# A change to a kernel

A Trainium2 kernel in raw Bass. Each change is traced through the code before it is run; then its result is given, and at the end why.

## The inputs

From the reference program:

~~~python
D_MODEL = 1024
BATCH = 1
SEQ = 512
DEPTH = 2
CHUNK = 64
Q_BLOCK = 128
EPS = 1e-6
NEG_INF = -1e30
MLA_HEADS = 8
QK_NOPE = 64
QK_ROPE = 32
V_HEAD = 64
Q_LORA = 256
KV_LORA = 128
ROPE_THETA = 10000.0
MLA_WIDTH = MLA_HEADS * V_HEAD
POOL_WINDOWS = (2, 4, 8, 16)
POOL_GROUPS = 4
POOL_GROUP_DIM = 64
POOL_WIDTH = POOL_GROUPS * POOL_GROUP_DIM
POOL_MAX_WIN = 16
SGU_BLOCK = 128
SGU_GROUPS = 4
SGU_GROUP_DIM = 64
SGU_WIDTH = SGU_GROUPS * SGU_GROUP_DIM
CONV_K = 3
CONV_WIDTH = 256
N_BRANCH = 4
D_FF = ((8 * D_MODEL + 3 * 256 - 1) // (3 * 256)) * 256
IN_SIZES = (Q_LORA, KV_LORA, QK_ROPE, POOL_WIDTH, SGU_WIDTH, SGU_WIDTH,
            CONV_WIDTH, CONV_WIDTH, CONV_WIDTH, N_BRANCH * D_MODEL)
IN_WIDTH = sum(IN_SIZES)
N_A = DEPTH // 2
N_B = DEPTH - N_A
LEFT_CHUNKS = 8
BAND = (LEFT_CHUNKS + 1) * CHUNK
PAD = LEFT_CHUNKS * CHUNK
D_RNN = D_MODEL
LRU_BLOCKS = 8
LRU_BW = D_RNN // LRU_BLOCKS
CONV_W = 4
LRU_C = 8.0
N_HEADS = 16
HEAD_DIM = D_MODEL // N_HEADS
def setup_inputs(seed=0):
    out = dict(first_inputs(seed))
    for name, value in second_inputs(seed + 1).items():
        if name != "x":
            out[name + "_2"] = value
    return out
def setup_inputs(seed=0):
    import zlib
    import numpy as np
    out = dict(_drawn_inputs(seed))
    spreads = {}
    factors = {'g_cq': 6.738,
     'g_ckv': 4.102,
     'a_norm_2': 4.298,
     'a_conv_b_2': 3.94,
     'a_b_gate_2': 8.0,
     'kv_norm_2': 8.0,
     'k_norm_2': 8.0,
     'b_norm_2': 8.0,
     'b_q_norm_2': 8.0,
     'b_rel_bias_2': 8.0}
    for name, (base, spread) in spreads.items():
        noise = np.random.default_rng([zlib.crc32(name.encode()), seed]).standard_normal(out[name].shape)
        drawn = base * np.exp(spread * noise) if base else spread * noise
        out[name] = __import__('jax').numpy.asarray(drawn.astype(out[name].dtype))
    for name, factor in factors.items():
        out[name] = (out[name] * factor).astype(out[name].dtype)
    return out
~~~

## The kernel

This version passes the check below. Parts that the changes do not touch are left out, as marked.

~~~python
import concourse.bass as bass
from concourse import mybir
from contextlib import ExitStack
F32 = mybir.dt.float32
F32R = mybir.dt.float32r
ALU = mybir.AluOpType
ACT = mybir.ActivationFunctionType
AX = mybir.AxisListType
P = 128
S = 512
# ... lines 11 to 16 stand in the diff
UNIT = 8 * P
WSLOTS = 4
AHEAD = 2
L1 = 2
H1, NOPE, ROPE, VH = 8, 64, 32, 64
QK = NOPE + ROPE
# ... lines 23 to 26 left out
U_LAYER = U_IN + U_SLOTS + U_YA + U_OUT + U_FFN
QK0, UV1 = 14, 16
N_OUT1, N_PART = 2 + 4 + 9 * H1 - 2 + DT, 1 + 3 * H1 - 1 + U_YA
H2, HD2 = 16, 64
QUARTERS = 4
U_AIN, U_AGATE, U_AOUT = 16, 2, DT
U_MLP = QUARTERS * 2 * DT
U_K, U_V, U_Q, U_O = DT, 8, DT, DT
U_SECOND = U_AIN + U_AGATE + U_AOUT + U_MLP + U_K + U_V + U_Q + U_O + U_MLP
NU = L1 * U_LAYER + U_SECOND
# ... lines 37 to 43 left out
VCOL, NV = {}, 0
# ... lines 45 to 47 left out
NORMS = {}
# ... lines 49 to 53 left out
    NORMS[_n] = (len(NORMS), _base, _pbase, _t, _pe)
# ... lines 55 to 58 left out
SPLIT, SRC, _at, _src = {}, {}, 0, 0
# ... lines 60 to 64 left out
    SPLIT[_n], SRC[_n] = _at, _src
    _at += _t
    _src += _t * _v
XDONE = {"post_mix0": 0, "post_ffn0": 8, "post_mix1": 16, "post_ffn1": 24, "a_out": 32, "mlp0": 40, "b_out": 48, "mlp1": 56}
def build(nc, xT, w_all, vecs, cossin, win_fix, pool_w, sgu_wT, sgu_b, sgu_g, bias2, outT):
    base = (nc.sbuf_base + 31) // 32 * 32
    place = [base]
    def at(name, shape, dt, offset):
        return nc.alloc_sbuf_tensor_at(name, shape, dt, offset=offset)
    def room(nbytes):
        o = place[0]
        place[0] += (nbytes + 31) // 32 * 32
        assert place[0] <= nc.sbuf_usable_end, place[0]
        return o
    KB = 1024
    X = at("X", [P, DT, S], F32, room(16 * KB))
    w_hi = at("w_hi", [P, WSLOTS, UNIT], F32R, room(WSLOTS * 4 * KB))
    ow = room(WSLOTS * 4 * KB)
    w_raw = at("w_raw", [P, WSLOTS, UNIT], F32, ow)
    w_lo = at("w_lo", [P, WSLOTS, UNIT], F32R, ow)
# ... lines 85 to 91 stand in the diff
    K1 = at("K1", [P, DT, S], F32, o1 + 16 * KB)
    Mp = at("Mp", [P, DT, S], F32, o1)
    G0 = at("G0", [P, DT, S], F32, o1 + 16 * KB)
    M_hi = at("M_hi", [P, DT, S], F32R, o1)
    M_lo = at("M_lo", [P, DT, S], F32R, o1 + 16 * KB)
# ... lines 97 to 103 left out
    o3 = room(30 * KB)
# ... lines 105 to 111 left out
    probs = at("probs", [P, 1280], F32, o3 + 12 * KB)
# ... lines 113 to 115 left out
    Kh = at("Kh", [P, S], F32, room(2 * KB))
    Dn = at("Dn", [P, DT, S], F32, o3)
    recp = at("recp", [P, DT, 520], F32, o3)
    lru_t = at("lru_t", [P, DT, S], F32, o3)
    lru_u = at("lru_u", [P, S], F32, o3 + 20 * KB)
# ... lines 121 to 128 stand in the diff
    ACC = at("ACC", [P, S], F32, og)
    SQ = at("SQ", [P, 2, S], F32, og + 2 * KB)
    G = at("G", [P, 3, S], F32, og)
    XS = at("XS", [P, 2, S], F32, room(4 * KB))
    V = at("V", [P, NV], F32, room(NV * 4))
    CS = at("CS", [P, S], F32, room(2 * KB))
# ... lines 135 to 142 stand in the diff
    sgub = at("sgub", [P, 2, P], F32, oy + 2 * KB)
# ... lines 144 to 149 stand in the diff
        ps = ctx.enter_context(nc.psum_tensor("ps", [P, 8, S], F32))
        def sem(n):
            return ctx.enter_context(nc.semaphore(n))
        w_loaded = [sem(f"w_loaded{i}") for i in range(WSLOTS)]
        w_hi_ready, w_lo_ready, w_used, unit_out = sem("w_hi_ready"), sem("w_lo_ready"), sem("w_used"), sem("unit_out")
        consts_loaded, consts_made = sem("consts_loaded"), sem("consts_made")
        x_loaded = [sem(f"x_loaded{k}") for k in range(DT)]
        tables_loaded = sem("tables_loaded")
# ... lines 158 to 164 stand in the diff
        hi_ready = sem("hi_ready")
        lo_ready = sem("lo_ready")
        chain = sem("chain")
        a_chain = sem("a_chain")
        part_mm, out_free = sem("part_mm"), sem("out_free")
        br_mm, br_act, br_vec = sem("br_mm"), sem("br_act"), sem("br_vec")
        s_ready, max_ready, exp_done, s_free = sem("s_ready"), sem("max_ready"), sem("exp_done"), sem("s_free")
        p_ready, t_done, pt_a, pt_v, pv_done = sem("p_ready"), sem("t_done"), sem("pt_a"), sem("pt_v"), sem("pv_done")
        sig_done = sem("sig_done")
# ... lines 174 to 180 stand in the diff
            return V[:, VCOL[name] + k:VCOL[name] + k + n]
        def f(ap):
            return ap.bitcast(F32)
# ... lines 184 to 189 stand in the diff
                        ffn=u + U_IN + U_SLOTS + U_YA + U_OUT)
        def a_unit(j):
            return j if j < QK0 else QK0 + 1 if j == 14 else UV1 + 1
# ... lines 193 to 207 left out
        UK = UM0 + U_MLP
        UVV = UK + U_K
        UQ = UVV + U_V
        UO = UQ + U_Q
# ... lines 212 to 232 left out
        def _(eng):
            made = [0]
            def make(ins):
                made[0] += 1
                ins.then_inc(consts_made, 1)
                eng.wait_ge(consts_made, made[0])
            make(eng.memset(ident[:], 0.0))
            make(eng.affine_select(out=ident[:], in_=ident[:], compare_op=ALU.not_equal, fill=1.0, base=0,
                                   pattern=[[-1, P]], channel_multiplier=1))
            make(eng.memset(ones[:], 1.0))
# ... lines 243 to 262 stand in the diff
                if isinstance(u, int) and u >= NU:
                    return
                act.wait_ge(w_loaded[c % WSLOTS], (u - (c % WSLOTS)) * (16 // WSLOTS) + 16)
# ... lines 266 to 272 stand in the diff
                        act.wait_ge(x_loaded[k], 16)
                    else:
                        act.wait_ge(ready[0], ready[1] + k + 1)
                    if on_pe:
                        if k >= 2:
                            act.wait_ge(sq_summed, pb // 8 * 7 + k - 1)
                        nc.scalar.activation(SQ[:, k % 2, :], src(k), ACT.Square).then_inc(sqp_ready, 1)
                    else:
                        if b + k >= 2:
                            act.wait_ge(sq_added, b + k - 1)
                        nc.scalar.activation(SQ[:, (b + k) % 2, :], src(k), ACT.Square).then_inc(sq_ready, 1)
                    if split:
                        nc.scalar.activation(dst(k), src(k), ACT.Copy, scale=v(name, k)).then_inc(hi_ready, 1)
                if meanwhile:
                    meanwhile()
# ... lines 288 to 293 stand in the diff
                for k in range(t):
                    act.wait_ge(src_ready, SRC[name] + k + 1)
# ... lines 296 to 326 stand in the diff
                    act.wait_ge(src_ready, SRC[f"conv{l}"] + k + 1)
                    nc.scalar.activation(Y_hi[:, 8 + k, :], XS[:, k, :], ACT.Copy).then_inc(hi_ready, 1)
            def gate(l, h, b):
                dst = G[:, b - 1, :] if b else G0[:, h, :]
                act.wait_ge(g_lin, l * 4 * DT + 4 * h + (b or 4))
                nc.scalar.activation(dst, dst, ACT.Sigmoid).then_inc(sig_done, 1)
            def slot(l, h):
# ... lines 334 to 340 left out
                off = 0
                for j in range(4):
                    w = P * (j + 1)
                    i = nc.scalar.activation(probs[:, off:off + w], score(j, 0, w), ACT.Exp, bias=st[:, g % 2, j:j + 1],
                                             scale=QK ** -0.5, accum_out=st[:, g % 2, 4 + j:5 + j])
# ... lines 346 to 477 left out
            def mlp(n, U0):
                norm(f"mlp{n}", lambda k: X[:, k, :], (x_done, XDONE["a_out" if n == 0 else "b_out"]), D, True, H_dst)
                def quarter(i):
                    for j in range(8):
                        u = i * 16 + (U0 + j)
                        tick(u, U0 + j)
                        act.wait_ge(w_used, u + 1)
                        nc.scalar.activation(fa[:, j % 2, :], ps[:, (U0 + j) % 4, :], ACT.Relu).then_inc(f_act, 1)
                        act.wait_ge(src_ready, i * 8 + (SRC[f"mlp{n}"] + j + 1))
                        nc.scalar.activation(Y_hi[:, j, :], XS[:, j % 2, :], ACT.Copy).then_inc(hi_ready, 1)
                    for m in range(8):
                        tick(i * 16 + (U0 + 8 + m), U0 + 8 + m)
                with act.Fori(0, QUARTERS - 1) as i:
# ... lines 491 to 518 stand in the diff
        def _(pe):
            MM = nc.tensor.matmul
            def three(out, wh, wl, xh, xl, start, stop):
                MM(out, wh, xh, start=start, stop=False)
                MM(out, wh, xl, start=False, stop=False)
                return MM(out, wl, xh, start=False, stop=stop)
            def unit(u, c, out, xh, xl, tiles, free, ready=None, squares=None, step=1, made=lo_ready):
                pe.wait_ge(w_lo_ready, u + 1)
                if free is not None:
                    pe.wait_ge(unit_out, free)
                s = c % WSLOTS
                for k in range(tiles):
                    if squares:
                        squares(k)
                    if ready is not None:
                        pe.wait_ge(made, ready + (step * (k + 1)))
                    m = three(out, w_hi[:, s, k * P:(k + 1) * P], w_lo[:, s, k * P:(k + 1) * P], xh(k), xl(k), k == 0, k == tiles - 1)
                m.then_inc(w_used, 1)
# ... lines 537 to 542 left out
            def square_sum(name):
                n, b, pb, t, on_pe = NORMS[name]
                def one(k):
                    if k == 0:
                        pe.wait_ge(std_ready, n)
                    pe.wait_ge(sqp_ready, pb + k + 1)
                    MM(ps[:, 7, :], ones[:], SQ[:, k % 2, :], start=k == 0, stop=k == t - 1).then_inc(sq_summed if k < t - 1 else ssum_ready, 1)
                return one
            def norm(name):
                n, b, pb, t, on_pe = NORMS[name]
                if on_pe:
                    for k in range(t):
                        square_sum(name)(k)
                    return
                pe.wait_ge(sq_added, b + t)
                if n:
                    pe.wait_ge(std_ready, n)
# ... lines 560 to 571 stand in the diff
                for i in range(4):
                    n = S - i * P
# ... lines 574 to 609 stand in the diff
            def project(l, u, o):
                pe.wait_ge(w_lo_ready, u + 1)
                s = u % WSLOTS
                for out, c, tiles, free in ((o, 0, (0, 1), o), (o + 1, 2 * P, (2,), o + 1)):
                    if o:
                        freed(l, free)
                    for n, k in enumerate(tiles):
                        c0 = c + n * P
                        m = three(ps[:, bank(out), :], w_hi[:, s, c0:c0 + P], w_lo[:, s, c0:c0 + P], C_hi[:, k, :], C_lo[:, k, :], n == 0, n == len(tiles) - 1)
                    m.then_inc(w_used if c else part_mm, 1)
            def slot(l, h):
                U, O, g = slot_units(l, h), slot_outs(h), l * H1 + h
                s0 = N_OUT1 * l
                if h:
                    pe.wait_ge(out_free, s0 + O["g"][1] - 1)
                    pe.wait_ge(pt_a, g)
                    pe.wait_ge(pt_v, g)
                else:
                    pe.wait_ge(unit_out, first_units(l)["slots"])
                for j in range(4):
                    m = MM(score(j, 0, P * (j + 1)), Qh[:, j * P:(j + 1) * P], Kh[:, 0:P * (j + 1)], start=True, stop=True)
                m.then_inc(s_ready, 1)
                def gate(b):
                    freed(l, O["g"][b])
                    unit(U["g"][b], U["g"][b], ps[:, bank(O["g"][b]), :], Hh, Hl, 8, None)
# ... lines 635 to 641 stand in the diff
                    pe.wait_ge(lo_ready, SPLIT[f"conv{l}"] + 2)
                for y in range(3):
                    freed(l, O["y"][y])
                    for n in range(2):
                        c0 = (2 * y + n) * P
                        m = three(ps[:, bank(O["y"][y]), :], w_hi[:, u % 4, c0:c0 + P], w_lo[:, u % 4, c0:c0 + P],
                                  Y_hi[:, 4 + 2 * y + n, :], Y_lo[:, 4 + 2 * y + n, :], n == 0, n == 1)
                    m.then_inc(w_used if y == 2 else part_mm, 1)
# ... lines 650 to 657 left out
            def attended(l):
                for q in range(U_YA):
                    u = first_units(l)["ya"] + q
                    pe.wait_ge(w_lo_ready, u + 1)
                    for e in range(2):
                        o = YA0 + 2 * q + e
                        freed(l, o)
                        for k in range(4):
                            if q == 0 and e == 0:
                                pe.wait_ge(lo_ready, SPLIT[f"att{l}"] + 2 * (k + 1))
# ... lines 668 to 674 stand in the diff
                unit(w0, w0, ps[:, w0 % 4, :], Hh, Hl, 8, w0 - 3 if l else None, SPLIT[f"pre_mix{l}"], square_sum(f"pre_mix{l}") if l else None)
                if l == 0:
                    norm("pre_mix0")
                gemm(w0 + 1, 4, Hh, Hl)
# ... lines 679 to 742 left out
            for u in (UG, UG + 1):
# ... lines 744 to 749 left out
                for q in range(4):
                    n = 4 * (u - UG) + q
                    pe.wait_ge(lo_ready, SPLIT["rec"] + n + 1)
                    for e in range(2):
                        c0 = (2 * q + e) * P
# ... lines 755 to 760 left out
            def mlp(n, U0):
                norm(f"mlp{n}")
                with pe.Fori(0, QUARTERS) as i:
                    for j in range(8):
                        unit(i * 16 + (U0 + j), U0 + j, ps[:, (U0 + j) % 4, :], Hh, Hl, 8, i * 16 + (U0 + j - 3),
                             None if j else SPLIT[f"mlp_in{n}"])
                    for m in range(8):
# ... lines 768 to 809 stand in the diff
            gemm(UO + 1, DT - 1, Yh, Yl)
            mlp(1, UM1)
        @block.vector
        def _(dve):
            VE = nc.vector
            links = [0]
            def link(ins):
                links[0] += 1
                ins.then_inc(chain, 1)
                dve.wait_ge(chain, links[0])
            def looped(n, per, body):
                base = links[0]
# ... lines 822 to 832 left out
            def add_squares(name, k):
                n, b, pb, t, on_pe = NORMS[name]
                dve.wait_ge(sq_ready, b + k + 1)
                if k == 0:
                    i = VE.tensor_copy(ACC[:], SQ[:, (b + k) % 2, :])
                else:
                    i = VE.tensor_tensor(ACC[:], ACC[:], SQ[:, (b + k) % 2, :], ALU.add)
                i.then_inc(sq_added, 1)
                dve.wait_ge(sq_added, b + k + 1)
# ... lines 842 to 849 left out
            def x_lo(split, gain, k):
                lo_gain(split, k, X[:, k, :], v(gain, k), H_hi[:, k, :], H_lo[:, k, :])
            def norm_x(name, split):
                for k in range(DT):
                    add_squares(name, k)
                    x_lo(split, name, k)
                link(root(name, RS[:]))
# ... lines 857 to 868 left out
            def scaled_out(u, dst):
                dve.wait_ge(w_used, u + 1)
                VE.tensor_tensor(dst, ps[:, u % 4, :], RS[:], ALU.mult).then_inc(unit_out, 1)
                dve.wait_ge(unit_out, u + 1)
            def copy_out(u, dst):
# ... lines 874 to 917 stand in the diff
            def shares(g, pr):
                dve.wait_ge(exp_done, g + 1)
                link(VE.reciprocal(st[:, g % 2, 12:16], st[:, g % 2, 4:8]))
                off = 0
                for j in range(4):
                    w = P * (j + 1)
                    o = pr[:, off:off + w]
                    i = VE.tensor_scalar(o, o, st[:, g % 2, 12 + j:13 + j], None, ALU.mult)
                    if j < 3:
                        link(i)
                    off += w
                i.then_inc(p_ready, 1)
                dve.wait_ge(p_ready, g + 1)
# ... lines 931 to 997 left out
                def low(m):
                    dve.wait_ge(merged_hi, l * DT + m + 1)
                    VE.tensor_tensor(M_lo[:, m, :], XS[:, m % 2, :], f(M_hi[:, m, :]), ALU.subtract).then_inc(merged_lo, 1)
                    dve.wait_ge(merged_lo, l * DT + m + 1)
# ... lines 1002 to 1191 left out
            def mlp(n, U0):
# ... lines 1193 to 1204 left out
                def body(i, lk):
                    ups(i, lk)
                    for m in range(8):
                        c = U0 + 8 + m
                        dve.wait_ge(w_used, i * 16 + (c + 1))
                        VE.tensor_tensor(X[:, m, :], X[:, m, :], ps[:, c % 4, :], ALU.add).then_inc(unit_out, 1)
                        dve.wait_ge(unit_out, i * 16 + (c + 1))
                looped(QUARTERS, 8, body)
# ... lines 1213 to 1241 stand in the diff
def lay_out(inp):
    import numpy as np
    def blocks(w, rows, cols):
# ... lines 1245 to 1249 left out
    def unit(parts):
        u = np.zeros((P, UNIT), np.float32)
        at = 0
        for b in parts:
            u[:, at:at + b.shape[1]] = b
            at += b.shape[1]
        units.append(u)
# ... lines 1257 to 1262 left out
        def head(h):
            c = h * QK + np.r_[0:96, 80:96, 64:80]
            unit(column(inp["w_uq"][l], c, range(2)) + [inp["w_ukv"][l][:, cols(h * P)]])
# ... lines 1266 to 1308 left out
    for half in range(2):
# ... lines 1310 to 1329 left out
    put("k_norm", np.tile(inp["k_norm_2"], 2)), put("q_norm", np.tile(inp["b_q_norm_2"][0], 2))
# ... lines 1331 to 1338 left out
    for half in range(2):
# ... lines 1340 to 1347 left out
    bias2 = inp["b_rel_bias_2"][0][:, np.clip(dist, -63, 128) + 63].transpose(1, 0, 2)
# ... lines 1349 to 1361 left out
~~~

## The check

Each version is built for the chip and then run in the instruction-level simulator with its race detector on. The run must end, and the outputs must be finite and agree with the reference within bounds. A version can fail by a data race, a semaphore race, a deadlock, NaN or inf, wrong values, a read of memory that it has not written, or a refusal by the build. The simulator fills memory that was never written with NaN and refuses most reads of bytes that still belong to an earlier tile. The race detector takes semaphore waits and drains, with what follows from them, as order. Queue order serves between TensorE's matmuls and transposes, except in the row-tile case below; on another engine it does not order a compute instruction's write after an earlier compute instruction's read, whatever the distance. It also counts as data races, when nothing orders them, two engines on one PSUM bank and 32-partition quadrant, reads included; two matmuls from different row tiles of one tiling mode into one bank and quadrant; and two Pool instructions in which different Q7 cores both read or both write the same 16 partitions, the cores being counted from each operand's start partition. A wait on an engine's compute instruction covers its earlier compute instructions. Most reads of SBUF or PSUM bytes last written under another tensor's name are refused, padding included.

## Change 1, to the kernel above

~~~diff
--- before.py
+++ after.py
@@ -11,6 +11,9 @@
 D = 1024
 DT = D // P
 SCORE_AT = ((1, 384), (2, 0), (1, 0), (0, 0))
+PROB_AT = tuple(b * S + c for b, c in SCORE_AT)
+NEAR, PROBS = 2 * P, 2 * P + 3 * 384
+V_BANK = ((4, 5, 0, 1), (2, 3, 6, 7))
 POOL_BANK = (4, 5, 6, 4)
 EPS = 1e-6
 NEG = -1e30
@@ -85,7 +88,8 @@
     oh = room(32 * KB)
     H_hi = at("H_hi", [P, DT, S], F32R, oh)
     H_lo = at("H_lo", [P, DT, S], F32R, oh + 16 * KB)
-    rel_bias = at("rel_bias", [P, H2, 2 * P], F32, oh)
+    probs2 = at("probs2", [P, 3, PROBS], F32, oh)
+    probsT2 = at("probsT2", [P, 2, 1280], F32, oh + 17 * KB)
     o1 = room(32 * KB)
     A = at("A", [P, 16, S], F32, o1)
     Q1 = at("Q1", [P, DT, S], F32, o1)
@@ -121,8 +125,7 @@
     fa = at("fa", [P, 2, S], F32, o3 + 16 * KB)
     fb = at("fb", [P, 2, S], F32, o3 + 20 * KB)
     V2 = at("V2", [P, 4, D], F32, o3)
-    probs2 = at("probs2", [P, 2, 1280], F32, oh + 16 * KB)
-    probsT2 = at("probsT2", [P, 1280], F32, oh + 26 * KB)
+    rel_bias = at("rel_bias", [P, H2, 2 * P], F32, o3 + 16 * KB)
     RS2 = at("RS2", [P, S], F32, room(2 * KB))
     RS = at("RS", [P, S], F32, room(2 * KB))
     og = room(6 * KB)
@@ -135,8 +138,6 @@
     ident = at("ident", [P, P], F32, room(512))
     ones = at("ones", [P, P], F32, room(512))
     ones64 = at("ones64", [P, P], F32, room(512))
-    sel_row = at("sel_row", [1, P], F32, room(512))
-    neg_row = at("neg_row", [1, 64], F32, room(256))
     winfix = at("winfix", [P, 2, 16], F32, room(128))
     poolw = at("poolw", [P, 2, 64], F32, room(512))
     sguw = at("sguw", [P, 4, P], F32, oy)
@@ -144,6 +145,8 @@
     sgug = at("sgug", [P, 256], F32, oy + 3 * KB)
     st = at("st", [P, 2, 16], F32, room(128))
     sp = at("sp", [P, 40], F32, room(160))
+    hn = at("hn", [P, 5, 8], F32, room(160))
+    far = at("far", [P, H2], F32, room(64))
     vnT = at("vnT", [P, 4, 256], F32, o3 + 12 * KB)
     ctx = ExitStack()
     with ctx:
@@ -158,7 +161,7 @@
         layer_loaded = sem("layer_loaded")
         x_done = sem("x_done")
         sqp_ready, sq_summed = sem("sqp_ready"), sem("sq_summed")
-        g_lin, rsT_sum, rsT_std = sem("g_lin"), sem("rsT_sum"), sem("rsT_std")
+        g_lin = sem("g_lin")
         gelu_in, cq_root = sem("gelu_in"), sem("cq_root")
         sq_ready, sq_added, ssum_ready, std_ready = sem("sq_ready"), sem("sq_added"), sem("ssum_ready"), sem("std_ready")
         src_ready = sem("src_ready")
@@ -174,7 +177,10 @@
         merged, merged_hi, merged_lo = sem("merged"), sem("merged_hi"), sem("merged_lo")
         f_lin, f_act = sem("f_lin"), sem("f_act")
         lru_act, lru_vec = sem("lru_act"), sem("lru_vec")
-        hn_sq, hn_mm, hn_std, hn_done = sem("hn_sq"), sem("hn_mm"), sem("hn_std"), sem("hn_done")
+        eps_ready = sem("eps_ready")
+        hn_sq, hn_mm, hn_mean, hn_root, hn_inv, hn_row, hn_turned, hn_done = (
+            sem("hn_sq"), sem("hn_mm"), sem("hn_mean"), sem("hn_root"), sem("hn_inv"), sem("hn_row"), sem("hn_turned"), sem("hn_done"))
+        inv_ready = sem("inv_ready")
         bias_loaded = sem("bias_loaded")
         stored = sem("stored")
         def v(name, k=0, n=1):
@@ -184,6 +190,8 @@
         def score(j, lo, hi):
             bank, c = SCORE_AT[j]
             return ps[:, bank, c + lo:c + hi]
+        def kept(g, j):
+            return probs2[:, g % 3, PROB_AT[j]:PROB_AT[j] + P * (j + 1)]
         def first_units(l):
             u = l * U_LAYER
             return dict(win=u, slots=u + U_IN, ya=u + U_IN + U_SLOTS, out=u + U_IN + U_SLOTS + U_YA,
@@ -243,20 +251,32 @@
             make(eng.memset(ones64[:], 0.0))
             make(eng.memset(ones64[0:64, 0:64], 1.0))
             make(eng.memset(ones64[64:128, 64:128], 1.0))
-            make(eng.memset(sel_row[:], 0.0))
-            make(eng.memset(sel_row[0:1, 0:64], 1.0))
-            make(eng.memset(neg_row[:], NEG))
             for rows, value, lo in ((Qh[96:128, :], 1.0, 0), (Kh[96:128, :], NEG, 64)):
                 make(eng.memset(rows, value))
                 make(eng.affine_select(out=rows, in_=rows, compare_op=ALU.is_ge, fill=0.0, base=-lo,
                                        pattern=[[1, S]], channel_multiplier=-P))
                 make(eng.affine_select(out=rows, in_=rows, compare_op=ALU.is_ge, fill=0.0, base=lo + 63,
                                        pattern=[[-1, S]], channel_multiplier=P))
-            with eng.Fori(0, NU // WSLOTS) as i:
+            def low(u, s):
+                eng.wait_ge(w_hi_ready, u + 1)
+                nc.gpsimd.tensor_tensor(w_lo[:, s, :], w_raw[:, s, :], f(w_hi[:, s, :]),
+                                        ALU.subtract).then_inc(w_lo_ready, 1)
+            with eng.Fori(0, UO // WSLOTS) as i:
                 for s in range(WSLOTS):
-                    eng.wait_ge(w_hi_ready, i * WSLOTS + (s + 1))
-                    nc.gpsimd.tensor_tensor(w_lo[:, s, :], w_raw[:, s, :], f(w_hi[:, s, :]),
-                                            ALU.subtract).then_inc(w_lo_ready, 1)
+                    low(i * WSLOTS + s, s)
+            low(UO, 0)
+            low(UO + 1, 1)
+            for h in range(H2):
+                g = 2 * H1 + h
+                eng.wait_ge(inv_ready, h + 1)
+                for j in range(4):
+                    i = nc.gpsimd.tensor_scalar(kept(g, j), kept(g, j), st[:, g % 2, 12 + j:13 + j], None, ALU.mult)
+                i.then_inc(p_ready, 1)
+                if h in (4, 7):
+                    low(UO + 2 + (h > 4), 2 + (h > 4))
+            with eng.Fori(UO // WSLOTS + 1, NU // WSLOTS) as i:
+                for s in range(WSLOTS):
+                    low(i * WSLOTS + s, s)
         @block.scalar
         def _(act):
             def split_weights(u, c):
@@ -266,7 +286,7 @@
                 nc.scalar.activation(w_hi[:, c % WSLOTS, :], w_raw[:, c % WSLOTS, :], ACT.Copy).then_inc(w_hi_ready, 1)
             def tick(u, c=None):
                 split_weights(u + AHEAD, (u if c is None else c) + AHEAD)
-            def norm(name, src, ready, d, split=None, dst=None, meanwhile=None):
+            def norm(name, src, ready, d, split=None, dst=None, meanwhile=None, by_token=False):
                 n, b, pb, t, on_pe = NORMS[name]
                 for k in range(t):
                     if ready is x_loaded:
@@ -288,6 +308,9 @@
                 act.wait_ge(ssum_ready, n + 1)
                 if not on_pe:
                     act.wait_ge(sq_added, b + t)
+                if by_token:
+                    nc.scalar.activation(st[:, 1, 8:12], ps[:, 7, 0:4], ACT.Sqrt, bias=v("eps"), scale=1.0 / d).then_inc(std_ready, 1)
+                    return
                 nc.scalar.activation(SQ[:, 0 if on_pe else (b + t) % 2, :], ps[:, 7, :], ACT.Sqrt, bias=v("eps"), scale=1.0 / d).then_inc(std_ready, 1)
             H_dst = lambda k: H_hi[:, k, :]
             def split_src(name, t, dst, src):
@@ -296,31 +319,32 @@
                     nc.scalar.activation(dst(k), src(k), ACT.Copy).then_inc(hi_ready, 1)
             def xs(name):
                 return lambda k: XS[:, k % 2, :]
+            def exps(g):
+                act.wait_ge(max_ready, g + 1)
+                for j in range(4):
+                    o = kept(g, j)
+                    i = nc.scalar.activation(o, o, ACT.Exp, bias=st[:, g % 2, j:j + 1], scale=1.0, accum_out=st[:, g % 2, 4 + j:5 + j])
+                i.then_inc(exp_done, 1)
             def attention(g0, heads):
                 def out_hi(g):
                     h = g - g0
                     r = slice(64 * (h % 2), 64 * (h % 2) + 64)
                     act.wait_ge(pv_done, g + 1)
                     nc.scalar.activation(Y_hi[r, h // 2, :], ps[r, 3 + 4 * (h % 2), :], ACT.Copy).then_inc(hi_ready, 1)
-                def exps(g):
-                    act.wait_ge(max_ready, g + 1)
-                    off = 0
-                    for j in range(4):
-                        w = P * (j + 1)
-                        o = probs2[:, g % 2, off:off + w]
-                        i = nc.scalar.activation(o, o, ACT.Exp, bias=st[:, g % 2, j:j + 1], scale=1.0, accum_out=st[:, g % 2, 4 + j:5 + j])
-                        off += w
-                    i.then_inc(exp_done, 1)
-                exps(g0)
                 for g in range(g0, g0 + heads):
+                    h = g - g0
+                    if h in (3, 6):
+                        tick(UO + (h > 3))
                     act.wait_ge(t_done, g + 1)
-                    act.wait_ge(pv_done, g)
-                    nc.scalar.activation(probsT2[:, 0:S], ps[:, 4, :], ACT.Copy)
-                    nc.scalar.activation(probsT2[:, S:S + 384], ps[:, 5, 0:384], ACT.Copy).then_inc(pt_a, 1)
-                    if g > g0:
+                    if h >= 2:
+                        act.wait_ge(pv_done, g - 1)
+                    nc.scalar.activation(probsT2[:, h % 2, 0:S], ps[:, 4, :], ACT.Copy)
+                    nc.scalar.activation(probsT2[:, h % 2, S:S + 384], ps[:, 5, 0:384], ACT.Copy)
+                    nc.scalar.activation(probsT2[:, h % 2, S + 384:1280], ps[:, 6, 0:384], ACT.Copy).then_inc(pt_a, 1)
+                    if h:
                         out_hi(g - 1)
-                    if g + 1 < g0 + heads:
-                        exps(g + 1)
+                    if h + 2 < heads:
+                        exps(g + 2)
                 out_hi(g0 + heads - 1)
             def conv_hi(l):
                 for k in range(2):
@@ -491,28 +515,55 @@
                     quarter(i)
                 quarter(QUARTERS - 1)
             mlp(0, UM0)
-            norm("kv_norm", lambda k: X[:, k, :], (x_done, XDONE["mlp0"]), D, True, H_dst)
-            act.wait_ge(rsT_sum, 1)
-            nc.scalar.activation(st[:, 1, 8:12], ps[:, 7, 0:4], ACT.Sqrt, bias=v("eps"), scale=1.0 / D).then_inc(rsT_std, 1)
-            def head_norms(u0, buf, base):
-                for t in range(8):
-                    tick(u0 + t)
-                    act.wait_ge(unit_out, u0 + t + 1)
-                    nc.scalar.activation(SQ[:, 0, :], buf[:, t, :], ACT.Square).then_inc(hn_sq, 1)
-                    act.wait_ge(hn_mm, base + t + 1)
-                    nc.scalar.activation(SQ[:, 1, :], ps[:, 7, :], ACT.Sqrt, bias=v("eps"), scale=1.0 / HD2).then_inc(hn_std, 1)
-                    act.wait_ge(hn_done, base + t + 1)
-            head_norms(UK, K1, 0)
-            for u in range(UVV, UVV + 8):
+            act.dma_start(rel_bias[:], bias2).then_inc(bias_loaded, 16)
+            norm("kv_norm", lambda k: X[:, k, :], (x_done, XDONE["mlp0"]), D, True, H_dst, by_token=True)
+            def head_raw(i, u, dst, scale):
+                act.wait_ge(w_used, u + 1)
+                if i >= 2:
+                    act.wait_ge(hn_mm, i - 1)
+                nc.scalar.activation(SQ[:, i % 2, :], ps[:, u % 4, :], ACT.Square)
+                nc.scalar.activation(dst, ps[:, u % 4, :], ACT.Copy, scale=scale).then_inc(hn_sq, 1)
+            def head_root(i):
+                act.wait_ge(hn_mean, i + 1)
+                nc.scalar.activation(hn[:, 1, :], hn[:, 0, :], ACT.Ln).then_inc(a_chain, 1)
+                act.wait_ge(a_chain, 5 * L1 + i + 1)
+                nc.scalar.activation(hn[:, 1, :], hn[:, 1, :], ACT.Exp, scale=-0.5).then_inc(hn_root, 1)
+            def head_row(i):
+                act.wait_ge(hn_inv, i + 1)
+                if i:
+                    act.wait_ge(hn_turned, i)
+                nc.scalar.activation(XS[:, 0, :].rearrange("p (n d) -> p n d", d=HD2), hn[:, 3, :, None].to_broadcast([P, 8, HD2]), ACT.Copy).then_inc(hn_row, 1)
+            act.wait_ge(sq_added, NORMS["mlp1"][1])
+            for t in range(8):
+                tick(UK + t)
+                if t:
+                    head_root(t - 1)
+                    head_row(t - 1)
+                head_raw(t, UK + t, K1[:, t, :], 1.0)
+            tick(UVV)
+            head_root(7)
+            head_row(7)
+            for u in range(UVV + 1, UVV + 8):
                 tick(u)
+                if u >= UVV + 5:
+                    for k in range(2 * (u - UVV - 5), 2 * (u - UVV - 5) + 2):
+                        act.wait_ge(w_used, u)
+                        nc.scalar.activation(H_hi[:, k, :], X[:, k, :], ACT.Copy, scale=v("b_norm", k)).then_inc(hi_ready, 1)
             act.wait_ge(w_used, UVV + 8)
-            for k in range(8):
+            for k in (6, 7):
                 nc.scalar.activation(H_hi[:, k, :], X[:, k, :], ACT.Copy, scale=v("b_norm", k)).then_inc(hi_ready, 1)
-            head_norms(UQ, Q1, 8)
-            act.wait_ge(w_used, UQ + 8)
-            act.dma_start(rel_bias[:], bias2).then_inc(bias_loaded, 16)
+            for t in range(8):
+                tick(UQ + t)
+                if t:
+                    head_root(8 + t - 1)
+                    head_row(8 + t - 1)
+                head_raw(8 + t, UQ + t, Q1[:, t, :], HD2 ** -0.5)
+            head_root(15)
+            exps(2 * H1)
+            head_row(15)
+            exps(2 * H1 + 1)
             attention(2 * H1, H2)
-            for u in range(UO, UO + 8):
+            for u in range(UO + 2, UO + 8):
                 tick(u)
             mlp(1, UM1)
         @block.tensor
@@ -560,12 +611,10 @@
                 MM(ps[:, 7, :], ones[:], ACC[:], start=True, stop=True).then_inc(ssum_ready, 1)
             def turn(probs_of, at, done):
                 col = [0, 0, 0, 256]
-                off = 0
                 for j in range(4):
                     for i in range(j + 1):
                         c0 = col[i] + (j - i) * P
-                        m = nc.tensor.transpose(ps[:, at[i], c0:c0 + P], probs_of[:, off + i * P:off + (i + 1) * P], ident[:])
-                    off += (j + 1) * P
+                        m = nc.tensor.transpose(ps[:, at[i], c0:c0 + P], probs_of(j)[:, i * P:(i + 1) * P], ident[:])
                 m.then_inc(done, 1)
             def values(out, Vt, h, prT):
                 o = 0
@@ -574,36 +623,32 @@
                     m = MM(out[:, i * P:S], Vt[:, i, h * 64:(h + 1) * 64], prT[:, o:o + n], start=i == 0, stop=i == 3)
                     o += n
                 m.then_inc(pv_done, 1)
+            def scores(h):
+                g = 2 * H1 + h
+                if h % 2 == 0:
+                    pe.wait_ge(hn_done, 8 + h // 2 + 1)
+                if h:
+                    pe.wait_ge(s_free, h)
+                r = slice(64 * (h % 2), 64 * (h % 2) + 64)
+                for j in range(4):
+                    m = MM(score(j, 0, P * (j + 1)), Q1[r, h // 2, j * P:(j + 1) * P], K1[r, h // 2, 0:P * (j + 1)], start=True, stop=True)
+                m.then_inc(s_ready, 1)
             def attention(g0, heads):
-                def scores(g):
-                    h = g - g0
-                    if g > g0:
-                        pe.wait_ge(s_free, g - g0)
-                    r = slice(64 * (h % 2), 64 * (h % 2) + 64)
-                    for j in range(4):
-                        w = P * (j + 1)
-                        MM(score(j, 0, w), Q1[r, h // 2, j * P:(j + 1) * P], K1[r, h // 2, 0:w], start=True, stop=False)
-                        m = MM(score(j, w - 64, w), sel_row[0:1, :], neg_row[0:1, :], start=False, stop=True)
-                    m.then_inc(s_ready, 1)
-                def turned(g):
-                    pe.wait_ge(p_ready, g + 1)
-                    pe.wait_ge(pt_a, g)
-                    pe.wait_ge(pt_v, g)
-                    turn(probs2[:, g % 2, :], (4, 5, 6, 6), t_done)
                 def valued(g):
                     h = g - g0
                     pe.wait_ge(pt_a, g + 1)
-                    pe.wait_ge(pt_v, g + 1)
                     if h >= 2:
                         pe.wait_ge(lo_ready, SPLIT["att2"] + h - 1)
-                    values(ps[64 * (h % 2):64 * (h % 2) + 64, 3 + 4 * (h % 2), :], V2, h, probsT2)
-                scores(g0)
+                    values(ps[64 * (h % 2):64 * (h % 2) + 64, 3 + 4 * (h % 2), :], V2, h, probsT2[:, h % 2, :])
                 for g in range(g0, g0 + heads):
-                    if g + 1 < g0 + heads:
-                        scores(g + 1)
-                    if g > g0:
+                    h = g - g0
+                    if h + 2 < heads:
+                        scores(h + 2)
+                    pe.wait_ge(p_ready, g + 1)
+                    pe.wait_ge(pt_a, g)
+                    turn(lambda j: kept(g, j), (4, 5, 6, 6), t_done)
+                    if h:
                         valued(g - 1)
-                    turned(g)
                 valued(g0 + heads - 1)
             def freed(l, o):
                 pe.wait_ge(out_free, N_OUT1 * l + o - 3)
@@ -635,7 +680,7 @@
                 for b in (1, 2, 3):
                     gate(b)
                 pe.wait_ge(p_ready, g + 1)
-                turn(probs, (0, 1, 2, 2), t_done)
+                turn(lambda j: probs[:, P * j * (j + 1) // 2:P * (j + 1) * (j + 2) // 2], (0, 1, 2, 2), t_done)
                 u = U["bcd"]
                 pe.wait_ge(w_lo_ready, u + 1)
                 if h == 0:
@@ -668,7 +713,7 @@
                             c0 = (4 * e + k) * P
                             m = three(ps[:, bank(o), :], w_hi[:, u % 4, c0:c0 + P], w_lo[:, u % 4, c0:c0 + P], Y_hi[:, k, :], Y_lo[:, k, :], k == 0, k == 3)
                         m.then_inc(w_used if e else part_mm, 1)
-            pe.wait_ge(consts_made, 15)
+            pe.wait_ge(consts_made, 12)
             for l in range(L1):
                 U = first_units(l)
                 w0 = U["win"]
@@ -768,42 +813,81 @@
                         c = U0 + 8 + m
                         unit(i * 16 + c, c, ps[:, c % 4, :], Yh, Yl, 8, i * 16 + (c - 3), None if m else i * 8 + SPLIT[f"mlp{n}"])
             mlp(0, UM0)
-            norm("kv_norm")
+            def head_sums(i):
+                pe.wait_ge(hn_sq, i + 1)
+                if i:
+                    pe.wait_ge(hn_mean, i)
+                else:
+                    pe.wait_ge(eps_ready, 1)
+                    pe.wait_ge(std_ready, NORMS["kv_norm"][0] + 1)
+                for j in range(4):
+                    m = MM(ps[:, 7, 2 * j:2 * j + 2], SQ[:, i % 2, j * P:(j + 1) * P], ones64[:, 0:P:HD2], start=True, stop=True)
+                m.then_inc(hn_mm, 1)
+            def head_turn(i):
+                pe.wait_ge(hn_row, i + 1)
+                if i:
+                    pe.wait_ge(hn_done, i)
+                for j in range(4):
+                    m = nc.tensor.transpose(ps[:, 6, j * P:(j + 1) * P], XS[:, 0, j * P:(j + 1) * P], ident[:])
+                m.then_inc(hn_turned, 1)
+            def between(i, at=4):
+                def one(k):
+                    if k == at:
+                        if i >= 2 and i % 8 != 1:
+                            head_turn(i - 2)
+                        if i % 8:
+                            head_sums(i - 1)
+                return one
             unit(UK, UK, ps[:, UK % 4, :], Hh, Hl, 8, UK - 3, SPLIT["kv_norm"])
-            pe.wait_ge(std_ready, NORMS["kv_norm"][0] + 1)
+            n, b, pb, t, on_pe = NORMS["kv_norm"]
+            pe.wait_ge(sq_added, b + t)
+            pe.wait_ge(std_ready, n)
             for j in range(4):
                 m = MM(ps[:, 7, j:j + 1], ACC[:, j * P:(j + 1) * P], ones[:, 0:1], start=True, stop=True)
-            m.then_inc(rsT_sum, 1)
-            def head_norm(t):
-                pe.wait_ge(hn_sq, t + 1)
-                if t == 0:
-                    pe.wait_ge(rsT_std, 1)
-                MM(ps[:, 7, :], ones64[:], SQ[:, 0, :], start=True, stop=True).then_inc(hn_mm, 1)
-            for u in range(UK + 1, UK + 8):
-                unit(u, u, ps[:, u % 4, :], Hh, Hl, 8, u - 3)
-                head_norm(u - UK - 1)
-            head_norm(7)
+            m.then_inc(ssum_ready, 1)
+            for t in range(1, 8):
+                if t >= 4:
+                    pe.wait_ge(hn_sq, t - 3)
+                unit(UK + t, UK + t, ps[:, t % 4, :], Hh, Hl, 8, UK + t - 3 if t < 4 else None, squares=between(t))
             for half in range(2):
                 for q in range(4):
                     u = UVV + 4 * half + q
                     pe.wait_ge(w_lo_ready, u + 1)
                     if q == 0:
-                        pe.wait_ge(unit_out, u)
+                        if half == 0:
+                            pe.wait_ge(hn_sq, 6)
+                        else:
+                            pe.wait_ge(hn_done, 8)
                     for k in range(2):
                         wh, wl = w_hi[:, u % 4, k * S:(k + 1) * S], w_lo[:, u % 4, k * S:(k + 1) * S]
+                        if half == 0 and k == 1 and q < 2:
+                            if q == 0:
+                                head_turn(6)
+                                head_sums(7)
+                            else:
+                                head_turn(7)
                         for i in range(4):
                             t = slice(i * P, (i + 1) * P)
                             first, last = q == 0 and k == 0, q == 3 and k == 1
-                            MM(ps[:, i, :], H_hi[:, 2 * q + k, t], wh, start=first, stop=False)
-                            MM(ps[:, i, :], H_hi[:, 2 * q + k, t], wl, start=False, stop=False)
-                            m = MM(ps[:, i, :], H_lo[:, 2 * q + k, t], wh, start=False, stop=last)
+                            o = ps[:, V_BANK[half][i], :]
+                            MM(o, H_hi[:, 2 * q + k, t], wh, start=first, stop=False)
+                            MM(o, H_hi[:, 2 * q + k, t], wl, start=False, stop=False)
+                            m = MM(o, H_lo[:, 2 * q + k, t], wh, start=False, stop=last)
                     m.then_inc(w_used, 1)
-            pe.wait_ge(unit_out, UQ)
-            for u in range(UQ, UQ + 8):
-                unit(u, u, ps[:, u % 4, :], Hh, Hl, 8, u - 3, SPLIT["b_norm"] if u == UQ else None)
-                if u > UQ:
-                    head_norm(8 + u - UQ - 1)
-            head_norm(15)
+            for t in range(8):
+                if t == 0:
+                    pe.wait_ge(unit_out, UVV + 4)
+                elif t == 1:
+                    pe.wait_ge(unit_out, UVV + 8)
+                elif t >= 4:
+                    pe.wait_ge(hn_sq, 8 + t - 3)
+                unit(UQ + t, UQ + t, ps[:, t % 4, :], Hh, Hl, 8, None, SPLIT["b_norm"] if t == 0 else None, squares=between(8 + t))
+            head_turn(14)
+            pe.wait_ge(hn_sq, 15)
+            scores(0)
+            head_sums(15)
+            scores(1)
+            head_turn(15)
             pe.wait_ge(hn_done, 16)
             attention(2 * H1, H2)
             unit(UO, UO, ps[:, UO % 4, :], Yh, Yl, 8, UO - 3, SPLIT["att2"], step=2)
@@ -874,44 +958,41 @@
                 dve.wait_ge(w_used, u + 1)
                 VE.tensor_copy(dst, ps[:, u % 4, :]).then_inc(unit_out, 1)
                 dve.wait_ge(unit_out, u + 1)
-            def attention(g0, heads):
+            def moved(h):
+                g = 2 * H1 + h
+                dve.wait_ge(s_ready, g + 1)
+                if h >= 3:
+                    dve.wait_ge(t_done, g - 2)
+                link(VE.tensor_copy(probs2[:, g % 3, 0:P * 2], score(3, 0, P * 2)))
+                link(VE.tensor_copy(probs2[:, g % 3, S:S + P], score(2, 0, P)))
+                link(VE.scalar_tensor_tensor(kept(g, 0), score(0, 0, P), 1.0, rel_bias[:, h, P:2 * P], ALU.mult, ALU.add))
+                near = ps[:].rearrange("p b s -> p (b s)")[:, NEAR:PROBS].rearrange("p (j c) -> p j c", c=384)[:, :, 0:2 * P]
+                dst = probs2[:, g % 3, NEAR:PROBS].rearrange("p (j c) -> p j c", c=384)[:, :, 0:2 * P]
+                VE.scalar_tensor_tensor(dst, near, 1.0, rel_bias[:, h, None, :].to_broadcast([P, 3, 2 * P]), ALU.mult, ALU.add).then_inc(s_free, 1)
+                dve.wait_ge(s_free, h + 1)
+            def maxima(h):
+                g = 2 * H1 + h
+                for j in range(4):
+                    link(VE.tensor_reduce(st[:, g % 2, 8 + j:9 + j], kept(g, j), AX.X, ALU.max))
+                VE.tensor_scalar(st[:, g % 2, 0:4], st[:, g % 2, 8:12], -1.0, None, ALU.mult).then_inc(max_ready, 1)
+                dve.wait_ge(max_ready, g + 1)
+            def inverse(h):
+                g = 2 * H1 + h
+                dve.wait_ge(exp_done, g + 1)
+                if h >= 2:
+                    dve.wait_ge(p_ready, g - 1)
+                VE.reciprocal(st[:, g % 2, 12:16], st[:, g % 2, 4:8]).then_inc(inv_ready, 1)
+                dve.wait_ge(inv_ready, h + 1)
+            def attention(heads):
                 def out_lo(h):
                     r = slice(64 * (h % 2), 64 * (h % 2) + 64)
                     lo_of("att2", h, Y_lo[r, h // 2, :], ps[r, 3 + 4 * (h % 2), :], Y_hi[r, h // 2, :])
-                def maxima(g):
-                    h = g - g0
-                    dve.wait_ge(s_ready, g + 1)
-                    dve.wait_ge(t_done, g - 1)
-                    off = 0
-                    for j in range(4):
-                        w = P * (j + 1)
-                        far = max(0, w - 2 * P)
-                        near = w - far
-                        link(VE.scalar_tensor_tensor(probs2[:, g % 2, off + far:off + w], score(j, far, w), HD2 ** -0.5,
-                                                     rel_bias[:, h, 2 * P - near:2 * P], ALU.mult, ALU.add))
-                        if far:
-                            i = VE.tensor_scalar(probs2[:, g % 2, off:off + far], score(j, 0, far), HD2 ** -0.5,
-                                                 rel_bias[:, h, 0:1], ALU.mult, ALU.add)
-                            link(i) if j < 3 else i.then_inc(s_free, 1)
-                        off += w
-                    dve.wait_ge(s_free, g - g0 + 1)
-                    off = 0
-                    for j in range(4):
-                        w = P * (j + 1)
-                        link(VE.tensor_reduce(st[:, g % 2, 8 + j:9 + j], probs2[:, g % 2, off:off + w], AX.X, ALU.max))
-                        off += w
-                    VE.tensor_scalar(st[:, g % 2, 0:4], st[:, g % 2, 8:12], -1.0, None, ALU.mult).then_inc(max_ready, 1)
-                    dve.wait_ge(max_ready, g + 1)
-                maxima(g0)
-                for g in range(g0, g0 + heads):
-                    h = g - g0
-                    shares(g, probs2[:, g % 2, :])
+                for h in range(heads):
+                    if h + 2 < heads:
+                        moved(h + 2)
+                        maxima(h + 2)
                     if h + 1 < heads:
-                        maxima(g + 1)
-                    dve.wait_ge(t_done, g + 1)
-                    dve.wait_ge(pv_done, g)
-                    VE.tensor_copy(probsT2[:, S + 384:1280], ps[:, 6, 0:384]).then_inc(pt_v, 1)
-                    dve.wait_ge(pt_v, g + 1)
+                        inverse(h + 1)
                     if h:
                         out_lo(h - 1)
                 out_lo(heads - 1)
@@ -1213,29 +1294,84 @@
                 for k in range(8):
                     dve.sem_inc(x_done, 1)
             mlp(0, UM0)
-            norm_x("kv_norm", "kv_norm")
-            dve.wait_ge(rsT_std, 1)
+            for k in range(DT):
+                add_squares("kv_norm", k)
+                x_lo("kv_norm", "kv_norm", k)
+            dve.wait_ge(ssum_ready, NORMS["kv_norm"][0] + 1)
+            e2 = hn[:, 4, :].rearrange("p (j n) -> p j n", n=2)
+            for q in range(2):
+                i = VE.tensor_scalar(e2[:, :, q:q + 1], ps[:, 7, 0:4].rearrange("p (j n) -> p j n", n=1), EPS / D, EPS * EPS, ALU.mult, ALU.add)
+                if q == 0:
+                    link(i)
+            i.then_inc(eps_ready, 1)
+            dve.wait_ge(eps_ready, 1)
+            dve.wait_ge(std_ready, NORMS["kv_norm"][0] + 1)
             link(VE.reciprocal(st[:, 0, 8:12], st[:, 1, 8:12]))
-            def head_norms(u0, buf, base, gain):
-                for t in range(8):
-                    scaled_out(u0 + t, buf[:, t, :])
-                    dve.wait_ge(hn_std, base + t + 1)
-                    link(VE.reciprocal(XS[:, 0, :], SQ[:, 1, :]))
-                    VE.scalar_tensor_tensor(buf[:, t, :], buf[:, t, :], v(gain), XS[:, 0, :], ALU.mult, ALU.mult).then_inc(hn_done, 1)
-                    dve.wait_ge(hn_done, base + t + 1)
-            head_norms(UK, K1, 0, "k_norm")
-            for half in range(2):
+            def head_mean(i):
+                dve.wait_ge(hn_mm, i + 1)
+                VE.scalar_tensor_tensor(hn[:, 0, :], ps[:, 7, 0:8], 1.0 / HD2, hn[:, 4, :], ALU.mult, ALU.add).then_inc(hn_mean, 1)
+                dve.wait_ge(hn_mean, i + 1)
+            def head_inverse(i):
+                dve.wait_ge(hn_root, i + 1)
+                link(VE.tensor_tensor(hn[:, 2, :], hn[:, 1, :], hn[:, 1, :], ALU.mult))
+                link(VE.tensor_tensor(hn[:, 2, :], hn[:, 2, :], hn[:, 0, :], ALU.mult))
+                link(VE.tensor_scalar(hn[:, 2, :], hn[:, 2, :], -0.5, 1.5, ALU.mult, ALU.add))
+                if i:
+                    dve.wait_ge(hn_row, i)
+                VE.tensor_tensor(hn[:, 3, :], hn[:, 1, :], hn[:, 2, :], ALU.mult).then_inc(hn_inv, 1)
+                dve.wait_ge(hn_inv, i + 1)
+            def head_scaled(i, dst, gain):
+                dve.wait_ge(hn_turned, i + 1)
+                VE.scalar_tensor_tensor(dst, dst, v(gain), ps[:, 6, :], ALU.mult, ALU.mult).then_inc(hn_done, 1)
+                dve.wait_ge(hn_done, i + 1)
+                dve.sem_inc(unit_out, 1)
+            def head(i):
+                if i >= 8:
+                    head_scaled(i, Q1[:, i - 8, :], "q_norm")
+                else:
+                    head_scaled(i, K1[:, i, :], "k_norm")
+            for t in range(1, 8):
+                if t >= 2:
+                    head(t - 2)
+                head_mean(t - 1)
+                head_inverse(t - 1)
+            head(6)
+            head_mean(7)
+            head_inverse(7)
+            head(7)
+            dve.wait_ge(bias_loaded, 16)
+            link(VE.tensor_copy(far[:].rearrange("p (h n) -> p h n", n=1), rel_bias[:, :, 0:1]))
+            for q in range(4):
+                hs = slice(4 * q, 4 * q + 4)
+                link(VE.tensor_tensor(rel_bias[:, hs, :], rel_bias[:, hs, :], far[:, hs, None].to_broadcast([P, 4, 2 * P]), ALU.subtract))
+            link(VE.memset(rel_bias[0:64, :, 192:256], NEG))
+            def v_out(half):
                 for q in range(3):
                     dve.sem_inc(unit_out, 1)
-                dve.wait_ge(w_used, UVV + 4 * half + 4)
                 for i_ in range(4):
-                    link(VE.tensor_scalar(V2[:, i_, half * S:(half + 1) * S], ps[:, i_, :], st[:, 0, 8 + i_:9 + i_], None, ALU.mult))
+                    link(VE.tensor_scalar(V2[:, i_, half * S:(half + 1) * S], ps[:, V_BANK[half][i_], :], st[:, 0, 8 + i_:9 + i_], None, ALU.mult))
                 dve.sem_inc(unit_out, 1)
+            dve.wait_ge(w_used, UVV + 4)
+            v_out(0)
             for k in range(8):
                 x_lo("b_norm", "b_norm", k)
-            head_norms(UQ, Q1, 8, "q_norm")
-            dve.wait_ge(bias_loaded, 16)
-            attention(2 * H1, H2)
+            dve.wait_ge(w_used, UVV + 8)
+            v_out(1)
+            for t in range(1, 8):
+                if t >= 2:
+                    head(8 + t - 2)
+                head_mean(8 + t - 1)
+                head_inverse(8 + t - 1)
+            head(14)
+            moved(0)
+            head_mean(15)
+            maxima(0)
+            head_inverse(15)
+            moved(1)
+            maxima(1)
+            inverse(0)
+            head(15)
+            attention(H2)
             for k in range(8):
                 add_to_x(UO + k, k, "b_out")
             mlp(1, UM1)
~~~

### Trace

1. The diff, hunk by hunk.
 - Constants: `PROB_AT`, `NEAR`=256, `PROBS`=1408, `V_BANK`.
 - SBUF: `probs2` becomes [P,3,1408] at `oh`, `probsT2` [P,2,1280] at oh+17 KB, `rel_bias` moves to o3+16 KB. `sel_row` and `neg_row` go; `hn` and `far` come.
 - Semaphores: the `rsT_*` pair goes; `eps_ready`, `inv_ready` and the new `hn_*` names come.
 - Pool: the weight loop is split around 16 probability scalings.
 - ACT: `norm` gains `by_token`; there are new `head_raw`, `head_root`, `head_row`; `exps` uses `kept`; all three `probsT2` copies are on ACT.
 - PE: `turn` takes a function; `scores` moves out of `attention`; `head_sums`, `head_turn` and `between` are new; V goes to banks (4,5,0,1) and (2,3,6,7); `consts_made` is 12.
 - DVE: `moved`, `maxima`, `inverse`, `head_mean`, `head_inverse`, `head_scaled`, and an epsilon computation `e2`.

2. Do the new probability offsets agree with the scores? `PROB_AT` gives j=0: 896..1024, j=1: 1024..1280, j=2: 512..896, j=3: 0..512. The strided view from 256 in steps of 384, 256 wide, covers 256..512, 640..896 and 1024..1280, which are the last 256 columns of j=3, 2 and 1. The copies take 0..256 and 512..640, and j=0 is separate. Every column that `kept` reads is written. The Trainium skill's page on advanced engine details says trn2 may read several PSUM banks in one instruction. Closed.

3. Do the buffers fit? `probs2` takes 3*1408*4 = 16896 bytes, below oh+17408 where `probsT2` starts; `probsT2` takes 10240 and ends at oh+27648, inside 32 KB. `rel_bias` runs from o3+16 KB to o3+32 KB, past the 30 KB room into what follows, apparently `Qh`. `Qh` belongs to the layer loop, which precedes it. `V2` ends at o3+16 KB. The removed rooms (512+256) exceed the added ones (160+64). Closed.

4. Does the early bias DMA overtake readers of `fa` or `fb`? ACT issues it after `mlp(0, UM0)`, whose last quarter waits `src_ready` for XS j=7. That value is produced by DVE from those buffers, so earlier DVE work is covered. The DVE lines are left out, but nothing printed contradicts this.

5. Is the mask kept? The old matmul added NEG to rows 0..63 of the last 64 columns of each block. Now `VE.memset(rel_bias[0:64, :, 192:256], NEG)` does so after the subtraction of `far`. Subtracting a per-head constant leaves the softmax unchanged, and the far columns then need zero. `consts_made`: three `make` calls are removed, 15-3 = 12. Closed.

6. Is the head norm right algebraically? The sums go into bank 7 columns 2j+n, with `ones64[:, 0:P:HD2]` selecting the two halves. `hn[:,4]` is EPS/D*ssum + EPS*EPS, which equals EPS times (mean+EPS), the correct epsilon for unscaled K and Q. Q carries HD2**-0.5 from `head_raw`. The values agree.

7. Can the tail deadlock? PE: `head_turn(14)`, `scores(0)`, `head_sums(15)`, `scores(1)`, `head_turn(15)`. DVE: `head(14)`, `moved(0)` on s_ready 17, `head_mean(15)`, `maxima(0)`, `head_inverse(15)`, `moved(1)`, which frees nothing that PE needs earlier. `scores(1)` needs s_free 1 from `moved(0)`. ACT: `head_root(15)`, `exps(16)` after `maxima(0)`, `head_row(15)` after `head_inverse(15)`, `exps(17)`. Each wait has its producer ahead. Closed.

8. Do the b_norm writes to H overtake half 1 of V? ACT at u=UVV+5 waits w_used UVV+5 before writing k=0,1, which unit UVV+4 read; u=UVV+6 and UVV+7 do k=2,3 and 4,5, and k=6,7 wait UVV+8. DVE's `x_lo` reads H_hi[k], and so follows ACT if `lo_gain`, whose lines are left out, waits for `hi_ready`. No fault shows.

9. Is bank 7 held by one engine at a time around `kv_norm`? PE writes `ps[:, 7, j:j + 1]` for four chunks, then `m.then_inc(ssum_ready, 1)`, reaching n+1.
 - ACT in `norm`: `act.wait_ge(ssum_ready, n + 1)`, then `sq_added` at b+t, then `nc.scalar.activation(st[:, 1, 8:12], ps[:, 7, 0:4], ACT.Sqrt, ...).then_inc(std_ready, 1)`.
 - DVE: `dve.wait_ge(ssum_ready, NORMS["kv_norm"][0] + 1)`, then two `VE.tensor_scalar(e2..., ps[:, 7, 0:4]...)`, a `link` between them, then `eps_ready`. Only after that does it `wait_ge(std_ready, ...)`.
 Both engines are released by the same increment and read bank 7 on all 128 partitions.

10. Does any wait order the two reads? ACT's `sq_added` comes from DVE's `add_squares`, before the e2 reads. Nothing on ACT waits on `eps_ready`; only PE's `head_sums(0)` does. DVE's wait on `std_ready` stands after its reads. `link` is DVE's own chain. The later PE write is ordered behind both readers, but they are not ordered with each other. The Trainium skill's PSUM page says a ScalarE read with a VectorE read on one bank and quadrant collides, and that colliding readers mostly get wrong data. The check counts it as a data race. Before the change only ACT read these sums.

11. Remaining places, briefly. In `attention`, ACT alone reads banks 4 to 6, and `moved` reads banks 0 to 2 under `s_ready`. `probs2` slot reuse at h>=3 waits t_done g-2, the turn of head h-3. `probsT2` reuse waits pv_done g-1, the values of head h-2. `inverse` waits p_ready g-1 before it overwrites st slot g%2. These close.

12. Weighing: layout, algebra and waits hold up elsewhere. The unordered ACT and DVE reads of bank 7 at `kv_norm` occur on every schedule, and come before the attention. The forecast is a data race there, a PSUM bank conflict.

Verdict before the run: it fails with a data race (chance of passing: 4 in 100).

### Result

The version failed with a data race.

~~~text
PsumBankConflict: PSUM bank conflict (core 0): Activation READ(ps) and the earlier DVE READ(ps) both use PSUM bank 7, partitions 0-31, and nothing orders them: the earlier instruction is DVE instruction #1278 and engine Activation is only synchronized with DVE instructions through #1277.
Prior Instruction I-16409 : DVE TensorScalarPtr wait:S[ssum_ready]>=15 out=[dt.float32@hn_107_set+32:[[40, 128], [2, 4]]] in=[dt.float32@ps_set+3584:[[4096, 128], [1, 4]], 0.0000000009765625, 0.000000000001] op0=AluOpType.mult reverse0=False op1=AluOpType.add reverse1=False apply_transpose=False is_tensor_scalar_addr=False is_scalar_tensor_tensor=False is_tensor_tensor_scan=False negate_second_output=False  update:S[chain]++1
Current Instruction I-2258 : ACT Activation wait:S[sq_added]>=62 out=[dt.float32@st_105_set+24:[[32, 128], [1, 4]]] in=[dt.float32@ps_set+3584:[[4096, 128], [1, 4]], dt.float32@V_95_set+194:[[195, 128], [1, 1]], 0.0009765625, 0] func=ActivationFunctionType.Sqrt  update:S[std_ready]++1
~~~

## Why change 1 failed

Another version passed the same check. Against the failing version:

~~~diff
--- before.py
+++ after.py
@@ -819,7 +819,6 @@
                     pe.wait_ge(hn_mean, i)
                 else:
                     pe.wait_ge(eps_ready, 1)
-                    pe.wait_ge(std_ready, NORMS["kv_norm"][0] + 1)
                 for j in range(4):
                     m = MM(ps[:, 7, 2 * j:2 * j + 2], SQ[:, i % 2, j * P:(j + 1) * P], ones64[:, 0:P:HD2], start=True, stop=True)
                 m.then_inc(hn_mm, 1)
@@ -833,7 +832,7 @@
             def between(i, at=4):
                 def one(k):
                     if k == at:
-                        if i >= 2 and i % 8 != 1:
+                        if i % 8 >= 2:
                             head_turn(i - 2)
                         if i % 8:
                             head_sums(i - 1)
@@ -1297,7 +1296,7 @@
             for k in range(DT):
                 add_squares("kv_norm", k)
                 x_lo("kv_norm", "kv_norm", k)
-            dve.wait_ge(ssum_ready, NORMS["kv_norm"][0] + 1)
+            dve.wait_ge(std_ready, NORMS["kv_norm"][0] + 1)
             e2 = hn[:, 4, :].rearrange("p (j n) -> p j n", n=2)
             for q in range(2):
                 i = VE.tensor_scalar(e2[:, :, q:q + 1], ps[:, 7, 0:4].rearrange("p (j n) -> p j n", n=1), EPS / D, EPS * EPS, ALU.mult, ALU.add)
@@ -1305,7 +1304,6 @@
                     link(i)
             i.then_inc(eps_ready, 1)
             dve.wait_ge(eps_ready, 1)
-            dve.wait_ge(std_ready, NORMS["kv_norm"][0] + 1)
             link(VE.reciprocal(st[:, 0, 8:12], st[:, 1, 8:12]))
             def head_mean(i):
                 dve.wait_ge(hn_mm, i + 1)
~~~

The rule comes from the check and the message: two engines on one PSUM bank and quadrant need an order, reads included. PE's `m.then_inc(ssum_ready, 1)` releases both readers of the four token sums in bank 7. DVE goes on through `dve.wait_ge(ssum_ready, NORMS["kv_norm"][0] + 1)`, printed as `S[ssum_ready]>=15`, and reads `ps[:, 7, 0:4]` for `e2`. ACT passes the same count, then `sq_added` (62), and reads the same columns for its Sqrt. Taken together, ACT's waits cover DVE only through #1277, as the message says; the first `e2` instruction is #1278. DVE's `std_ready` wait stands after its reads, so nothing orders the pair.

The repair puts `dve.wait_ge(std_ready, ...)` before the reads. `std_ready` is the Sqrt's own increment, so this is a cure. It makes the later DVE wait redundant, and PE's `std_ready` wait too, because `eps_ready` now implies it.

A chip can be harmed too: the Trainium skill's PSUM page measured a ScalarE read against a VectorE read on one bank and quadrant raising `PSUM_COLLISION`, with mostly wrong data. Whether these short reads overlap in time is not run.

The repair's `if i % 8 >= 2:` removes another fault: `between(8)` satisfied `i >= 2 and i % 8 != 1` and issued `head_turn(6)` a second time.

The trace in hindsight. The cause was right. Steps 9 and 10 decided it: one `ssum_ready` increment frees both readers, and no wait joins them.

Step 10, "only PE's head_sums(0) does", is false: `dve.wait_ge(eps_ready, 1)` also waits on it, which does not order ACT.

Step 12, "layout, algebra and waits hold up elsewhere", is false. `between(8)` repeats `head_turn(6)`: `hn_turned` reaches 9 before `head_turn(8)`, so `head_scaled(8)` can pass early. Bank 6, which V half 1 uses, is rewritten inside unit `UQ`, which has waited for `unit_out` UVV+4 and for nothing that covers `v_out(1)`. Its outcome is not run; the passing version removes it.

Steps 4 and 8 rested partly on left-out DVE lines. The passing version's run settles them in the simulator only.

To carry over. When a second engine starts to read a PSUM bank and quadrant that another engine reads, check that the two readers are ordered with each other, as here by a wait on the first reader's completion, and not merely behind the producer. When per-item calls move into a callback with a modulo guard, enumerate the guard at the group boundary, here index 8.
